# Rework of the input-norm statistics and of the low-half weight split across engines in the GLU phase

A Trainium2 kernel in raw Bass, reviewed for correctness before it was run.

## The reference

~~~python
import jax
import jax.numpy as jnp
from jax import lax
import numpy as np
D_MODEL = 2048
BATCH = 1
SEQ = 256
DEPTH = 1
DEC_BATCH = 1
DEC_SEQ = 32
PAST_LEN = 128
CHUNK = 64
D_CONV = 1024
CONV_WIDTH = 31
N_HEADS = 16
N_KV_HEADS = 4
HEAD_DIM = 64
GROUP = N_HEADS // N_KV_HEADS
D_ATTN = N_HEADS * HEAD_DIM
KV_DIM = N_KV_HEADS * HEAD_DIM
D_MIX = D_CONV + D_ATTN
IN_COLS = 2 * D_CONV + D_ATTN + 2 * KV_DIM
ROT_DIM = HEAD_DIM // 4
ROPE_THETA = 500000.0
WINDOW = 128
WINDOW_CHUNKS = WINDOW // CHUNK
N_MEM = 256
MEM_HEADS = 4
MEM_HEAD_DIM = 128
D_MEM = MEM_HEADS * MEM_HEAD_DIM
PEER_HEADS = 8
N_KEYS = 128
N_EXPERTS = N_KEYS * N_KEYS
PEER_DK = 256
PEER_TOPK = 16
PEER_BLOCK = 256
EPS = 1e-6
NEG = -1e30
kernel_name = "hymba_conformer_swa_peer_stream_step"
def rmsnorm(x, g):
    xf = x.astype(jnp.float32)
    y = xf * lax.rsqrt(jnp.mean(xf * xf, axis=-1, keepdims=True) + EPS)
    return (y * g.astype(jnp.float32)).astype(x.dtype)
def layernorm(x, g, b):
    xf = x.astype(jnp.float32)
    mu = jnp.mean(xf, axis=-1, keepdims=True)
    var = jnp.mean(jnp.square(xf - mu), axis=-1, keepdims=True)
    y = (xf - mu) * lax.rsqrt(var + EPS) * g.astype(jnp.float32) + b.astype(jnp.float32)
    return y.astype(x.dtype)
def partial_rope(x, pos):
    half = ROT_DIM // 2
    inv_freq = jnp.power(jnp.float32(ROPE_THETA), -(2.0 * jnp.arange(half, dtype=jnp.float32)) / ROT_DIM)
    ang = pos.astype(jnp.float32)[:, None] * inv_freq[None, :]
    cos = jnp.cos(ang)[None, :, None, :]
    sin = jnp.sin(ang)[None, :, None, :]
    xr = x[..., :ROT_DIM].astype(jnp.float32)
    x1, x2 = xr[..., :half], xr[..., half:]
    rot = jnp.concatenate([x1 * cos - x2 * sin, x2 * cos + x1 * sin], axis=-1).astype(x.dtype)
    return jnp.concatenate([rot, x[..., ROT_DIM:]], axis=-1)
def sink_gqa_attention(q, k, v, sinks, mask):
    lead = q.shape[:-3]
    tq, hd = q.shape[-3], q.shape[-1]
    qg = q.reshape(lead + (tq, N_KV_HEADS, GROUP, hd))
    s = jnp.einsum('...qkgd,...skd->...kgqs', qg, k).astype(jnp.float32) * (hd ** -0.5)
    if mask is not None:
        s = jnp.where(mask, s, NEG)
    sink = jnp.broadcast_to(sinks.astype(jnp.float32).reshape(N_KV_HEADS, GROUP, 1, 1), s.shape[:-1] + (1,))
    p = jax.nn.softmax(jnp.concatenate([s, sink], axis=-1), axis=-1)[..., :-1]
    o = jnp.einsum('...kgqs,...skd->...qkgd', p.astype(v.dtype), v)
    return o.reshape(lead + (tq, N_HEADS, hd))
def swa_prompt(q, k, v, sinks):
    b, t = q.shape[:2]
    nc = t // CHUNK
    qc = q.reshape(b, nc, CHUNK, N_HEADS, HEAD_DIM)
    def band(a):
        ac = a.reshape(b, nc, CHUNK, N_KV_HEADS, HEAD_DIM)
        ap = jnp.pad(ac, ((0, 0), (WINDOW_CHUNKS, 0), (0, 0), (0, 0), (0, 0)))
        return jnp.concatenate([ap[:, j:j + nc] for j in range(WINDOW_CHUNKS + 1)], axis=2)
    kb, vb = band(k), band(v)
    offs = jnp.repeat(jnp.arange(WINDOW_CHUNKS + 1) - WINDOW_CHUNKS, CHUNK)
    key_chunk = jnp.arange(nc)[:, None] + offs[None, :]
    mask = (key_chunk >= 0)[None, :, None, None, None, :]
    o = sink_gqa_attention(qc, kb, vb, sinks, mask)
    return o.reshape(b, t, D_ATTN)
def conformer_conv(a, hist, dw_w, dw_b, ln_g, ln_b):
    glu = a[..., :D_CONV] * jax.nn.sigmoid(a[..., D_CONV:])
    xin = jnp.concatenate([hist.astype(glu.dtype), glu], axis=1)
    y = lax.conv_general_dilated(xin, dw_w[:, None, :].astype(xin.dtype), window_strides=(1,), padding='VALID',
                                 dimension_numbers=('NWC', 'WIO', 'NWC'), feature_group_count=D_CONV)
    y = jax.nn.silu(layernorm(y + dw_b, ln_g, ln_b))
    return y, xin[:, -(CONV_WIDTH - 1):]
def memory_kv(mem, norm_mem_g, w_ck, w_cv):
    b = mem.shape[0]
    mn = rmsnorm(mem, norm_mem_g)
    mk = (mn @ w_ck).reshape(b, -1, MEM_HEADS, MEM_HEAD_DIM)
    mv = (mn @ w_cv).reshape(b, -1, MEM_HEADS, MEM_HEAD_DIM)
    return mk, mv
def cross_attention(xn, mk, mv, w_cq, w_co):
    b, t = xn.shape[:2]
    q = (xn @ w_cq).reshape(b, t, MEM_HEADS, MEM_HEAD_DIM)
    s = jnp.einsum('bqhd,bshd->bhqs', q, mk).astype(jnp.float32) * (MEM_HEAD_DIM ** -0.5)
    p = jax.nn.softmax(s, axis=-1)
    o = jnp.einsum('bhqs,bshd->bqhd', p.astype(mv.dtype), mv).reshape(b, t, D_MEM)
    return o @ w_co
def peer_ffn(xn, w_q, sub_keys, u, v):
    b, t, d = xn.shape
    n = b * t
    xf = xn.reshape(n, d)
    q = (xf @ w_q).reshape(n, PEER_HEADS, 2, PEER_DK // 2)
    s = jnp.einsum('nhpd,hpkd->nhpk', q, sub_keys).astype(jnp.float32)
    sv, si = lax.top_k(s, PEER_TOPK)
    cand = (sv[:, :, 0, :, None] + sv[:, :, 1, None, :]).reshape(n, PEER_HEADS, PEER_TOPK * PEER_TOPK)
    cidx = (si[:, :, 0, :, None] * N_KEYS + si[:, :, 1, None, :]).reshape(n, PEER_HEADS, PEER_TOPK * PEER_TOPK)
    tv, tsel = lax.top_k(cand, PEER_TOPK)
    eidx = jnp.take_along_axis(cidx, tsel, axis=-1).reshape(n, PEER_HEADS * PEER_TOPK)
    g = jax.nn.softmax(tv, axis=-1).reshape(n, PEER_HEADS * PEER_TOPK).astype(xn.dtype)
    nb = -(-n // PEER_BLOCK)
    pad = nb * PEER_BLOCK - n
    xb = jnp.pad(xf, ((0, pad), (0, 0))).reshape(nb, PEER_BLOCK, d)
    ib = jnp.pad(eidx, ((0, pad), (0, 0))).reshape(nb, PEER_BLOCK, PEER_HEADS * PEER_TOPK)
    gb = jnp.pad(g, ((0, pad), (0, 0))).reshape(nb, PEER_BLOCK, PEER_HEADS * PEER_TOPK)
    def expert_block(args):
        xt, it, gt = args
        act = jax.nn.gelu(jnp.einsum('nd,ned->ne', xt, u[it]), approximate=False) * gt
        return jnp.einsum('ne,ned->nd', act, v[it])
    y = lax.map(expert_block, (xb, ib, gb)).reshape(nb * PEER_BLOCK, d)[:n]
    return y.reshape(b, t, d)
def layer_forward(h, pos, conv_hist, swa_k_hist, swa_v_hist, mem_k, mem_v,
                  norm_mix_g, w_in, conv_dw_w, conv_dw_b, conv_ln_g, conv_ln_b, swa_sinks, w_out,
                  norm_cross_g, w_cq, w_co, norm_ffn_g, peer_wq, peer_subkeys, peer_u, peer_v):
    b, t = h.shape[:2]
    xn = rmsnorm(h, norm_mix_g)
    proj = xn @ w_in
    c0 = 2 * D_CONV
    a = proj[..., :c0]
    q = partial_rope(proj[..., c0:c0 + D_ATTN].reshape(b, t, N_HEADS, HEAD_DIM), pos)
    k = partial_rope(proj[..., c0 + D_ATTN:c0 + D_ATTN + KV_DIM].reshape(b, t, N_KV_HEADS, HEAD_DIM), pos)
    v = proj[..., c0 + D_ATTN + KV_DIM:].reshape(b, t, N_KV_HEADS, HEAD_DIM)
    if conv_hist is None:
        conv_hist = jnp.zeros((b, CONV_WIDTH - 1, D_CONV), dtype=a.dtype)
    conv_out, new_conv = conformer_conv(a, conv_hist, conv_dw_w, conv_dw_b, conv_ln_g, conv_ln_b)
    if swa_k_hist is None:
        attn_out = swa_prompt(q, k, v, swa_sinks)
        new_k, new_v = k[:, -WINDOW:], v[:, -WINDOW:]
    else:
        k_all = jnp.concatenate([swa_k_hist.astype(k.dtype), k], axis=1)
        v_all = jnp.concatenate([swa_v_hist.astype(v.dtype), v], axis=1)
        attn_out = sink_gqa_attention(q, k_all, v_all, swa_sinks, None).reshape(b, t, D_ATTN)
        new_k, new_v = k_all[:, -WINDOW:], v_all[:, -WINDOW:]
    h = h + jnp.concatenate([conv_out, attn_out], axis=-1) @ w_out
    h = h + cross_attention(rmsnorm(h, norm_cross_g), mem_k, mem_v, w_cq, w_co)
    h = h + peer_ffn(rmsnorm(h, norm_ffn_g), peer_wq, peer_subkeys, peer_u, peer_v)
    return h, new_conv, new_k, new_v
def setup_inputs(seed: int = 0) -> dict:
    key = jax.random.key(seed)
    ks = jax.random.split(key, 32)
    def nrm(k, shape, scale):
        return jax.random.normal(k, shape, jnp.float32) * scale
    def gain(k, shape):
        return 1.0 + 0.01 * jax.random.normal(k, shape, jnp.float32)
    return {
        "x_prompt": nrm(ks[0], (BATCH, SEQ, D_MODEL), 1.0),
        "x_sample": nrm(ks[1], (DEC_BATCH, DEC_SEQ, D_MODEL), 1.0),
        "mem_prompt": nrm(ks[2], (BATCH, N_MEM, D_MODEL), 1.0),
        "cache_conv": nrm(ks[3], (DEPTH, DEC_BATCH, CONV_WIDTH - 1, D_CONV), 0.5),
        "cache_swa_k": nrm(ks[4], (DEPTH, DEC_BATCH, WINDOW, N_KV_HEADS, HEAD_DIM), 1.0),
        "cache_swa_v": nrm(ks[5], (DEPTH, DEC_BATCH, WINDOW, N_KV_HEADS, HEAD_DIM), 1.0),
        "cache_mem_k": nrm(ks[6], (DEPTH, DEC_BATCH, N_MEM, MEM_HEADS, MEM_HEAD_DIM), 1.0),
        "cache_mem_v": nrm(ks[7], (DEPTH, DEC_BATCH, N_MEM, MEM_HEADS, MEM_HEAD_DIM), 1.0),
        "norm_mix_g": gain(ks[8], (DEPTH, D_MODEL)),
        "w_in": nrm(ks[9], (DEPTH, D_MODEL, IN_COLS), D_MODEL ** -0.5),
        "conv_dw_w": nrm(ks[10], (DEPTH, CONV_WIDTH, D_CONV), CONV_WIDTH ** -0.5),
        "conv_dw_b": nrm(ks[11], (DEPTH, D_CONV), 0.01),
        "conv_ln_g": gain(ks[12], (DEPTH, D_CONV)),
        "conv_ln_b": nrm(ks[13], (DEPTH, D_CONV), 0.01),
        "swa_sinks": nrm(ks[14], (DEPTH, N_HEADS), 0.5),
        "w_out": nrm(ks[15], (DEPTH, D_MIX, D_MODEL), D_MIX ** -0.5),
        "norm_cross_g": gain(ks[16], (DEPTH, D_MODEL)),
        "norm_mem_g": gain(ks[17], (DEPTH, D_MODEL)),
        "w_cq": nrm(ks[18], (DEPTH, D_MODEL, D_MEM), D_MODEL ** -0.5),
        "w_ck": nrm(ks[19], (DEPTH, D_MODEL, D_MEM), D_MODEL ** -0.5),
        "w_cv": nrm(ks[20], (DEPTH, D_MODEL, D_MEM), D_MODEL ** -0.5),
        "w_co": nrm(ks[21], (DEPTH, D_MEM, D_MODEL), D_MEM ** -0.5),
        "norm_ffn_g": gain(ks[22], (DEPTH, D_MODEL)),
        "peer_wq": nrm(ks[23], (DEPTH, D_MODEL, PEER_HEADS * PEER_DK), D_MODEL ** -0.5),
        "peer_subkeys": nrm(ks[24], (DEPTH, PEER_HEADS, 2, N_KEYS, PEER_DK // 2), (PEER_DK // 2) ** -0.5),
        "peer_u": nrm(ks[25], (DEPTH, N_EXPERTS, D_MODEL), D_MODEL ** -0.5),
        "peer_v": nrm(ks[26], (DEPTH, N_EXPERTS, D_MODEL), PEER_HEADS ** -0.5),
        "norm_final_g": gain(ks[27], (D_MODEL,)),
    }
def reference(x_prompt, x_sample, mem_prompt, cache_conv, cache_swa_k, cache_swa_v, cache_mem_k, cache_mem_v,
              norm_mix_g, w_in, conv_dw_w, conv_dw_b, conv_ln_g, conv_ln_b, swa_sinks, w_out,
              norm_cross_g, norm_mem_g, w_cq, w_ck, w_cv, w_co,
              norm_ffn_g, peer_wq, peer_subkeys, peer_u, peer_v, norm_final_g):
    pos_p = jnp.arange(x_prompt.shape[1], dtype=jnp.int32)
    pos_s = PAST_LEN + jnp.arange(x_sample.shape[1], dtype=jnp.int32)
    hp, hs = x_prompt, x_sample
    conv_p, k_p, v_p, mk_p, mv_p = [], [], [], [], []
    conv_s, k_s, v_s = [], [], []
    for l in range(DEPTH):
        lw = (norm_mix_g[l], w_in[l], conv_dw_w[l], conv_dw_b[l], conv_ln_g[l], conv_ln_b[l], swa_sinks[l], w_out[l],
              norm_cross_g[l], w_cq[l], w_co[l], norm_ffn_g[l], peer_wq[l], peer_subkeys[l], peer_u[l], peer_v[l])
        mk, mv = memory_kv(mem_prompt, norm_mem_g[l], w_ck[l], w_cv[l])
        hp, c_new, k_new, v_new = layer_forward(hp, pos_p, None, None, None, mk, mv, *lw)
        conv_p.append(c_new)
        k_p.append(k_new)
        v_p.append(v_new)
        mk_p.append(mk)
        mv_p.append(mv)
        hs, c_new, k_new, v_new = layer_forward(hs, pos_s, cache_conv[l], cache_swa_k[l], cache_swa_v[l],
                                                cache_mem_k[l], cache_mem_v[l], *lw)
        conv_s.append(c_new)
        k_s.append(k_new)
        v_s.append(v_new)
    y_prompt = rmsnorm(hp, norm_final_g)
    y_sample = rmsnorm(hs, norm_final_g)
    return (y_prompt, y_sample, jnp.stack(conv_p), jnp.stack(k_p), jnp.stack(v_p), jnp.stack(mk_p), jnp.stack(mv_p),
            jnp.stack(conv_s), jnp.stack(k_s), jnp.stack(v_s))
_drawn_inputs = setup_inputs
def setup_inputs(seed=0):
    import zlib
    import numpy as np
    out = dict(_drawn_inputs(seed))
    spreads = {}
    factors = {'norm_mix_g': 4.559,
     'conv_dw_b': 3.139,
     'conv_ln_g': 4.309,
     'conv_ln_b': 4.744,
     'swa_sinks': 64.0,
     'norm_cross_g': 8.0,
     'norm_mem_g': 5.651,
     'norm_ffn_g': 18.333,
     'norm_final_g': 31.669}
    for name, (base, spread) in spreads.items():
        noise = np.random.default_rng([zlib.crc32(name.encode()), seed]).standard_normal(out[name].shape)
        drawn = base * np.exp(spread * noise) if base else spread * noise
        out[name] = jnp.asarray(drawn.astype(out[name].dtype))
    for name, factor in factors.items():
        out[name] = (out[name] * factor).astype(out[name].dtype)
    return out
~~~

## The kernel before

This version passed the check below.

Parts that the change does not touch are left out, as marked.

~~~python
from contextlib import ExitStack, contextmanager
import concourse.bass as bass
import numpy as np
from concourse import mybir
F32 = mybir.dt.float32
F32R = mybir.dt.float32r
U32 = mybir.dt.uint32
ALU = mybir.AluOpType
ACT = mybir.ActivationFunctionType
AX = mybir.AxisListType
ds = bass.ds
P = 128
D = 2048
DT = D // P
NP_, NS = 256, 32
N = NP_ + NS
MEM = 256
CONV = 1024
CT = CONV // P
TAPS = 31
HIST = TAPS - 1
XW = HIST + NP_ + HIST + NS
YW = XW - HIST
S0 = HIST + NP_
HD = 64
CHUNK = 64
WINDOW = 128
PAST = 128
MH = 4
K16 = 16
NKEYS = 128
EPS = 1e-6
LOWEST = -3.0e38
ROT = 16
THETA = 500000.0
GLU0, VKQ0, MEM0, OUT0, CQ0, CO0, PQ0, U0, V0 = 0, 16, 28, 36, 52, 56, 60, 76, 204
SLOTS = V0 + 128
RAW = 4
AHEAD = 2
MEM_K0, MEM_STEP = 0, 4
MEM_PARTS = 8 * DT // MEM_STEP
MEM_TWICE = 12
CONV_VKQ = 3
LN_K0 = 6
SILU_K = {13: (0, 4), 15: (4, 8)}
CONV_HI_K = {14: (0, 2), 16: (2, 4), 17: (4, 6), 18: (6, 8)}
ROPE = (0, 2, 3, 4, 5, 1, 6, 7, 8, 9)
ROPE_EARLY = 5
RSTD = (1, 0, 0, 1, 0)
XROW_IT, HST_IT = 29, 30
CO_NEXT = {8: 2, 11: 3}
NA = 32
NU = NP_ - NA
UNITS, HEADS = 18, 8
GROUP = P // NA
GROUPS = HEADS // GROUP
PICKS_A = GROUPS * K16
SAMPLE_UNIT, SAMPLE_PAIR = 16, 8
PAIR_ORDER = (0, 1, 4, 2, 5, 3, 6, 7, 8)
PICKS = 32
DC = D // 512
PQ_PARTS = {3: (0, 0), 4: (0, 1), 5: (1, 0), 6: (1, 1), 8: (2, 0), 9: (2, 1), 10: (3, 0), 11: (3, 1), 14: (8, 0)}
PQ_TOP, PQ_EXP, PQ_GATES = {6: 0, 11: 1}, {7: 0, 12: 1}, {7: 0, 12: 1}
PQ_PACK = {9: 0, 14: 1}
PQ_SUMS = {12: 8, 13: 8}
PARTS = {4: (8, 1), 8: (9, 0), 12: (9, 1), 16: (4, 0), 20: (4, 1), 24: (5, 0), 28: (5, 1), 31: (10, 0), 35: (10, 1), 38: (11, 0),
         42: (11, 1), 45: (6, 0), 49: (6, 1), 52: (7, 0), 56: (7, 1), 60: (12, 0), 64: (12, 1), 68: (13, 0), 73: (13, 1),
         77: (14, 0), 81: (14, 1), 85: (15, 0), 90: (15, 1), 95: (16, 0), 99: (16, 1), 103: (17, 0), 107: (17, 1)}
TOP = {12: 4, 28: 2, 42: 5, 56: 3, 73: 6, 90: 7, 107: 8}
EXP = {n + 1: p for n, p in TOP.items()}
GATES = {n + 2: p for n, p in TOP.items()}
PACK = {32: 2, 60: 3}
SUM_UNITS = ((1, 1), (1, 2), (1, 3), (0, 1), (1, 4), (1, 5), (0, 2), (0, 3), (1, 6), (1, 7), (0, 4), (0, 5), (0, 6), (0, 7))
SUMS = {1: 6, 2: 6, 3: 4, 5: 6, 6: 5, 7: 5, 15: 5, 17: 5, 19: 6, 31: 4, 32: 4, 33: 4, 36: 4, 37: 4, 39: 4, 40: 4, 41: 4,
        46: 4, 47: 4, 48: 4, 51: 4, 53: 4, 54: 4, 55: 4, 57: 4, 59: 5, 61: 5, 62: 6, 63: 5, 65: 5, 66: 6,
        76: 4, 78: 4, 79: 4, 80: 4, 82: 4, 84: 4, 86: 4, 88: 4, 93: 8, 94: 8, 96: 8, 98: 8}
DOT_SLOTS = list(range(10, 71, 4)) + [78, 82, 86, 90] + list(range(92, 116, 2))
A_DOTS = {n: g for g, n in enumerate(DOT_SLOTS)}
A_GELUS = {24: 0, 40: 1, 56: 2, 72: 3, 92: 4, 100: 5, 108: 6, 116: 7}
A_CHUNK = 4
WRITES = ((1, 0), (1, 1), (1, 2), (1, 3), (0, 0), (0, 1), (1, 4), (1, 5), (0, 2), (0, 3), (1, 6), (1, 7), (0, 4), (0, 5), (0, 6), (0, 7))
A_PICKS = {(1, 2): {2: 0, 4: 1}, (1, 3): {8: 2}, (0, 0): {8: 3}, (0, 1): {0: 4, 12: 5}, (1, 4): {0: 6, 4: 7}, (1, 5): {0: 8, 6: 9},
           (0, 2): {0: 10, 6: 11}, (0, 3): {0: 12, 6: 13}, (1, 6): {0: 14, 6: 15}, (1, 7): {0: 16, 8: 17}, (0, 4): {2: 18, 10: 19},
           (0, 5): {4: 20}, (0, 6): {0: 21, 4: 22, 9: 23, 13: 24}, (0, 7): {0: 25, 3: 26, 8: 27, 13: 28}}
A_CELLS = {(0, 1): 0, (1, 5): 1, (0, 3): 2, (1, 7): 3, (0, 5): 4}
V_DOTS = {2 * n: n for n in range(PICKS)}
V_GELU = 2 * PICKS
V_ADDS = {V_GELU + 1 + 13 * n // 8: n for n in range(PICKS)}
BLK = 8
NBLK = 128 // BLK
C_ID, C_ONE, C_IOTA, C_ROT, C_COS, C_SIN, C_TOK = 0, 128, 256, 384, 512, 800, 1088
C_W = 1091
Q_GMIX, Q_GCROSS, Q_GMEM, Q_GFFN, Q_GFIN, Q_CW, Q_CB, Q_LG, Q_LB, Q_SINK = 0, 16, 32, 48, 64, 80, 328, 336, 344, 352
Q_W = 364
# ... lines 95 to 124 left out
def build(nc, dr):
    swa = swa_units()
    ctx = ExitStack()
    with ctx:
        def sb(where, name, shape, dt=F32):
            return where.enter_context(nc.sbuf_tensor(name, shape, dt))
        def sem(name):
            return ctx.enter_context(nc.semaphore(name))
# ... lines 133 to 251 left out
        acc = ctx.enter_context(nc.psum_tensor("acc", [P, 4, 512], F32))
        mis = ctx.enter_context(nc.psum_tensor("mis", [P, 4, 512], F32))
# ... lines 254 to 258 left out
        spare = hT[:].rearrange("p a n -> p (a n)")
        part3, sres = spare[0:NS, 0:D], spare[0:NS, D:2 * D]
        ssq, sroot, srstd, stmp = sqt[:, 0:16], sqt[:, 16:20], sqt[:, 20:24], sqt[:, 24:28]
        def bcast(ap, n, axis):
            return ap.unsqueeze(axis).broadcast_to(list(ap.shape[:axis]) + [n] + list(ap.shape[axis:]))
        const_in, par_in = sem("const_in"), sem("par_in")
        mem_in = [sem(f"mem_in{n}") for n in range(4)]
        x_in = [sem(f"x_in{n}") for n in range(4)]
        xg_ready = sem("xg_ready")
        mem_sq, mem_ready, mem_stat = sem("mem_sq"), sem("mem_ready"), sem("mem_stat")
        raw_in = [sem(f"raw_in{n}") for n in range(RAW)]
        hi_done, lo_done, slot_used = sem("hi_done"), sem("lo_done"), sem("slot_used")
        acc_free = sem("acc_free")
        split_hi, split_lo = sem("split_hi"), sem("split_lo")
        sq_done, sq_used = sem("sq_done"), sem("sq_used")
        stat_done, root_done, rstd_done = sem("stat_done"), sem("root_done"), sem("rstd_done")
        pool_own, dve_own = sem("pool_own"), sem("dve_own")
        gate_done, sig_done, sgr_done = sem("gate_done"), sem("sig_done"), sem("sgr_done")
        hist_in, cache_in, conv_dve = sem("hist_in"), sem("cache_in"), sem("conv_dve")
        hist_zero, eps_ready, early_out, top_ready = sem("hist_zero"), sem("eps_ready"), sem("early_out"), sem("top_ready")
        vt_done, vt_out = sem("vt_done"), sem("vt_out")
        rot_done, rope_done = sem("rot_done"), sem("rope_done")
        ln_stat, ln_mean, ln_sq, ln_var, ln_root, ln_scaled, silu_done = (
            sem("ln_stat"), sem("ln_mean"), sem("ln_sq"), sem("ln_var"), sem("ln_root"), sem("ln_scaled"), sem("silu_done"))
        sinks_ready, ln_added, ln_used = sem("sinks_ready"), sem("ln_added"), sem("ln_used")
# ... lines 284 to 307 left out
        out_done = sem("out_done")
        def slot_no(base, i, s, stride=4):
            return base + stride * i + s
        def mem_step(part):
# ... lines 312 to 336 left out
        SWA = dict(units=swa, sems=sw, scores=swa_scores, value=swa_value, result=swa_result, scale=HD ** -0.5)
        block = ctx.enter_context(nc.Block())
        @block.sync
        def _(sp):
            sp.dma_start(par[:], dr["par"]).then_inc(par_in, 16)
            for n in range(4):
                sp.dma_start(hT[:, 4 * n:4 * n + 4, :], dr["xT"][:, 4 * n:4 * n + 4, :]).then_inc(x_in[n], 16)
                if n == 0:
                    sp.dma_start(raw[:, 0], dr["w_mix"][0]).then_inc(raw_in[0], 16)
            sp.dma_start(raw[:, 1], dr["w_mix"][1]).then_inc(raw_in[1], 16)
            sp.dma_start(cst[:], dr["cst"]).then_inc(const_in, 16)
            for s in range(2, RAW):
                sp.dma_start(raw[:, s], dr["w_mix"][s]).then_inc(raw_in[s], 16)
            def stream(name, base, start, n_iters):
                with sp.Fori(start, n_iters) as i:
                    for s in range(4):
                        sp.wait_ge(slot_used, slot_no(base, i, s) - RAW + 1)
                        sp.dma_start(raw[:, s], dr[name][4 * i + s]).then_inc(raw_in[s], 16)
            stream("w_mix", GLU0, 1, 5)
            sp.wait_ge(slot_used, VKQ0)
# ... lines 357 to 361 left out
            for b in range(NBLK):
                if b % 4 == 0:
                    sp.wait_ge(slot_used, MEM0 + b // 4 + 1)
                    s = b // 4
                    sp.dma_start(raw[:, s], dr["w_mem"][4 + s]).then_inc(raw_in[s], 16)
                sp.dma_start(dr["G"][b].rearrange("p j n -> p (j n)").rearrange("p (a c) -> p a c", a=4), bcast(zero[:], 4, 1)).then_inc(zero_out, 16)
            sp.dma_start(dr["ha"].rearrange("p j n -> p (j n)").rearrange("p (a c) -> p a c", a=8), bcast(zero[:], 8, 1)).then_inc(zero_out, 16)
# ... lines 369 to 380 left out
            for n in range(120, 128):
                sp.wait_ge(slot_used, U0 + n - RAW + 1)
                sp.dma_start(raw[:, n % 4], dr["u"][n]).then_inc(raw_in[n % 4], 16)
                if n == 121:
                    sp.wait_ge(h_out, 32)
# ... lines 386 to 396 left out
            sp.wait_ge(hst_out, 16)
            def v_iteration(i, last):
                for s in range(16):
                    b = 2 * i + s // 8
                    sp.wait_ge(slot_used, slot_no(V0, i, s, 16) - RAW + 1)
                    sp.dma_start(raw[:, s % 4], dr["v"][16 * i + s]).then_inc(raw_in[s % 4], 16)
                    if last and s >= 8:
                        continue
# ... lines 405 to 427 left out
        def _(act):
            def hi_next(base, i, s, stride=4):
                n = s + AHEAD
                act.wait_ge(raw_in[n % 4], 16 * (base // 4 + (stride // 4) * i + n // 4 + 1))
                act.activation(wh[:, n % 4], raw[:, n % 4], ACT.Copy).then_inc(hi_done, 1)
            def split(dst, src, gain):
                act.activation(dst, src, ACT.Copy, scale=gain).then_inc(split_hi, 1)
            def one(ap):
                return ap.rearrange("p a n -> p (a n)")
            def norm_root(n, src, which, count, cols=N):
                act.wait_ge(which, count)
                if n:
                    act.wait_ge(rstd_done, n)
                act.activation(root[:, 0:cols], src[:, 0:cols], ACT.Sqrt, bias=eps[:, 0:1], scale=1.0 / D).then_inc(root_done, 1)
            act.wait_ge(par_in, 16)
            for t in range(DT):
                if t % 4 == 0:
                    act.wait_ge(x_in[t // 4], 16)
                if t == 4:
                    act.wait_ge(raw_in[0], 16)
                    act.activation(wh[:, 0], raw[:, 0], ACT.Copy).then_inc(hi_done, 1)
                split(xh[:, t, :], hT[:, t, :], par[:, Q_GMIX + t:Q_GMIX + t + 1])
            act.wait_ge(raw_in[1], 16)
            act.activation(wh[:, 1], raw[:, 1], ACT.Copy).then_inc(hi_done, 1)
            def glu_iteration(i, first=False, last=False):
                for s in range(4):
                    if not (last and s >= 4 - AHEAD):
                        hi_next(GLU0, i, s)
                    if last:
                        for t in range(4 * s, 4 * s + 4):
                            act.activation(xg[:, t, :], hT[:, t, :], ACT.Copy, scale=par[:, Q_GMIX + t:Q_GMIX + t + 1]).then_inc(xg_ready, 1)
                    if first and s == 0:
                        act.wait_ge(eps_ready, 1)
                        norm_root(0, mis[:, 2], sq_used, 8)
                    if s % 2 == 0:
                        act.wait_ge(gate_done, 2 * i + s // 2 + 1)
                        act.activation(gsb[:, 1, :], gsb[:, 0, :], ACT.Sigmoid).then_inc(sig_done, 1)
            glu_iteration(0, True)
            with act.Fori(1, 3) as i:
                glu_iteration(i)
            glu_iteration(3, last=True)
            act.wait_ge(lo_done, VKQ0)
            act.sem_inc(hi_done, OUT0 - VKQ0)
            for n in range(4):
                at = slice(4 * n, 4 * n + 4)
                act.wait_ge(mem_in[n], 16)
                act.activation(memsq[:, at, :], memT[:, at, :], ACT.Square).then_inc(mem_sq, 1)
                act.wait_ge(mem_sq, n + 1)
                for m in range(4 * n, 4 * n + 4):
                    ins = act.activation(memT[:, m, :], memT[:, m, :], ACT.Copy, scale=par[:, Q_GMEM + m:Q_GMEM + m + 1])
                ins.then_inc(mem_ready, 1)
            for n, (bank, ln, tiles) in enumerate(((0, P, (0, 2)), (1, P, (2, 3)), (2, CHUNK, (3, 4)), (3, NS, (4, 5)))):
                act.wait_ge(vt_done, 1 + n)
                nt = tiles[1] - tiles[0]
                act.activation(vtok[0:ln, tiles[0]:tiles[1], :],
                               mis[0:ln, bank, 0:256 * nt].rearrange("p (t c) -> p t c", t=nt), ACT.Copy).then_inc(vt_out, 1)
            def attention(A, hooks):
                S, units, n = A["sems"], A["units"], len(A["units"])
                for k in range(n + 4):
                    if k in hooks:
                        hooks[k]()
                    if 0 <= k - 3 < n:
# ... lines 490 to 493 left out
                        R = un["rows"]
                        for m, (a, ln, _) in enumerate(un["pieces"]):
                            last = act.activation(probT[0:ln, 2 * m:2 * m + un["subs"], 0:R],
                                                  mis[0:ln, 2, 256 * m:256 * m + P * un["subs"]].rearrange("p (j r) -> p j r", r=P)[:, :, 0:R], ACT.Copy)
                        last.then_inc(S["turnout"], 1)
                    if 0 <= k - 4 < n:
                        act.wait_ge(S["value"], k - 3)
                        dh, _, src = A["result"](units[k - 4])
                        act.activation(dh, src, ACT.Copy).then_inc(S["valhi"], 1)
                    if k < n:
                        un, r = units[k], k % 2
                        R = un["rows"]
# ... lines 506 to 511 left out
                        if A is SWA:
                            last = act.activation(small[:, r, 8:8 + un["subs"]], small[:, r, 4:4 + un["subs"]], ACT.Exp)
                        last.then_inc(S["prob"], 1)
            def ln_squares():
                act.wait_ge(ln_mean, 2)
                for c in range(4):
                    if c >= 2:
                        act.wait_ge(ln_used, c - 1)
                    act.activation(sqb[:, c % 2], y[:, 2 * c:2 * c + 2, :], ACT.Square).then_inc(ln_sq, 1)
            def ln_rootf():
                act.wait_ge(ln_var, 1)
# ... lines 523 to 528 left out
            def conv_hi(t0, t1):
                for t in range(t0, t1):
                    act.wait_ge(silu_done, t + 1)
                    act.activation(xh[:, t, :], y[:, t, :], ACT.Copy).then_inc(split_hi, 1)
            def mem_root():
                norm_root(1, acc[:, 1], mem_stat, 1, MEM)
# ... lines 535 to 538 left out
            for h in range(2):
                act.wait_ge(vt_done, 5 + h)
                act.activation(mvtok[:, :, 2 * P * h:2 * P * h + 2 * P], mis[:, h, :].rearrange("p (m c) -> p m c", m=2),
                               ACT.Copy).then_inc(vt_out, 1)
            act.wait_ge(split_lo, DT + CT)
            act.wait_ge(slot_used, OUT0)
            act.wait_ge(early_out, 16 * 7)
# ... lines 546 to 550 left out
            def cross_exp(h):
# ... lines 552 to 555 left out
                for t, (rows, src) in enumerate(((P, mis[:, 0, 0:MEM]), (P, mis[:, 0, MEM:2 * MEM]), (NS, sample_bank(h)[0:NS, 0:MEM]))):
                    last = act.activation(cprob[0:rows, r, MEM * t:MEM * t + MEM], src, ACT.Exp, bias=small[0:rows, r, 3 + t:4 + t],
                                          scale=P ** -0.5, accum_out=small[0:rows, r, 6 + t:7 + t])
                last.then_inc(cr["prob"], 1)
            def cross_turnout(h):
                act.wait_ge(cr["turned"], h + 1)
# ... lines 562 to 632 left out
            def gelu_of(it_before):
# ... lines 634 to 636 left out
                act.dma_start(dr["h"][it_before], hbg[:, 4:8, :]).then_inc(h_out, 16)
            def u_iteration(it, gelu=True, hook=None):
                for s in range(4):
                    hi_next(U0, it, s)
# ... lines 641 to 654 left out
            act.sem_inc(gelu_done, 1)
            def row_evac(to, c, count):
                if c == 0:
                    act.wait_ge(xrow_turned, count)
                act.activation(to[:, 512 * c:512 * c + 512], mis[:, c, :], ACT.Copy).then_inc(xrow_out, 1)
            def hst_evac(s):
                if s == 0:
                    act.wait_ge(hst_turned, 1)
                act.activation(hst[0:NS, 512 * s:512 * s + 512], mis[0:NS, s, :], ACT.Copy).then_inc(hst_copied, 1)
            def four_times(count):
                act.wait_ge(xs_ready, count)
                act.activation(xs4[:], bcast(xs[:], P // NS, 2), ACT.Copy).then_inc(xs4_ready, 1)
            def gelu_a(c):
# ... lines 668 to 700 left out
            gelu_of(31)
            def v_iteration(i, last, hook=None):
                for s in range(16):
                    if not (last and s >= 16 - AHEAD):
# ... lines 705 to 724 left out
            final_root(2, NS)
            act.wait_ge(slot_used, V0)
            for n, t in enumerate((1, 0)):
                act.wait_ge(pv_done, n + 1)
                for c in range(DC):
                    act.activation(yout[:, t, 512 * c:512 * c + 512], banks[t][c], ACT.Square,
                                   accum_out=ssq[:, DC * t + c:DC * t + c + 1]).then_inc(fin_sq, 1)
                act.wait_ge(fin_sum, n + 1)
                final_root(t, P)
        @block.vector
        def _(dve):
            own = Own(dve, dve_own)
            def lo_next(base, i, s, stride=4):
                n = s + AHEAD
                dve.wait_ge(hi_done, slot_no(base, i, s, stride) + AHEAD + 1)
                dve.tensor_tensor(wl[:, n % 4], raw[:, n % 4], wh[:, n % 4].bitcast(F32), ALU.subtract).then_inc(lo_done, 1)
            def slot_ready(base, i, s, stride=4):
                dve.wait_ge(slot_used, slot_no(base, i, s, stride) + 1)
            def split(dst, src, gain, hi, count):
                dve.wait_ge(split_hi, count)
                dve.scalar_tensor_tensor(dst, src, gain, hi.bitcast(F32), ALU.mult, ALU.subtract).then_inc(split_lo, 1)
            def one(ap):
                return ap.rearrange("p a n -> p (a n)")
            def norm_recip(n, src, cols=N):
                r, t = rstd[:, RSTD[n], 0:cols], root[:, 0:cols]
                dve.wait_ge(root_done, n + 1)
                own.done(dve.reciprocal(r, t))
                own.wait(0)
# ... lines 753 to 758 left out
                own.wait(0)
                dve.tensor_tensor(r, r, t, ALU.mult).then_inc(rstd_done, 1)
                dve.wait_ge(rstd_done, n + 1)
            dve.sem_inc(acc_free, 4)
            dve.memset(eps[:], EPS).then_inc(eps_ready, 1)
            dve.wait_ge(par_in, 16)
            dve.tensor_scalar(negsink[:], sinks, -1.0, None, ALU.mult).then_inc(sinks_ready, 1)
            for t in range(DT):
                if t == 4:
                    dve.wait_ge(hi_done, 1)
                    dve.tensor_tensor(wl[:, 0], raw[:, 0], wh[:, 0].bitcast(F32), ALU.subtract).then_inc(lo_done, 1)
                split(xl[:, t, :], hT[:, t, :], par[:, Q_GMIX + t:Q_GMIX + t + 1], xh[:, t, :], t + 1)
            dve.wait_ge(hi_done, 2)
            dve.tensor_tensor(wl[:, 1], raw[:, 1], wh[:, 1].bitcast(F32), ALU.subtract).then_inc(lo_done, 1)
            def conv(ct, first, n0, n1):
                for n in range(n0, n1):
                    a = n % 2
# ... lines 776 to 782 left out
                    if n >= 2:
                        own.wait(1)
                    elif not first:
                        dve.wait_ge(conv_dve, ct)
                    if n == 0:
                        own.done(dve.tensor_scalar(cacc[:, 0, :], x, w, par[:, ds(Q_CB + ct, 1)], ALU.mult, ALU.add))
                    elif n == 1:
                        own.done(dve.tensor_scalar(cacc[:, 1, :], x, w, None, ALU.mult))
                    else:
                        own.done(dve.scalar_tensor_tensor(cacc[:, a, :], x, w, cacc[:, a, :], ALU.mult, ALU.add))
            def glu_iteration(i, with_conv, first=False, last=False):
                for s in range(4):
                    if not (last and s >= 4 - AHEAD):
                        lo_next(GLU0, i, s)
                    if first and s == 0:
                        norm_recip(0, mis[:, 2])
                    slot_ready(GLU0, i, s)
                    if s % 2 == 0:
                        if not (first and s == 0):
                            dve.wait_ge(sig_done, 2 * i + s // 2)
                        dve.tensor_tensor(gsb[:, 0, :], acc[:, s, 0:N], rstd[:, 1, :], ALU.mult).then_inc(gate_done, 1)
                        dve.wait_ge(gate_done, 2 * i + s // 2 + 1)
                        dve.sem_inc(acc_free, 1)
                    else:
                        dve.wait_ge(sgr_done, 2 * i + s // 2 + 1)
                        ct = 2 * i + s // 2
                        dve.tensor_tensor(one(glu[:, ds(ct, 1), HIST:HIST + NP_]), acc[:, s, 0:NP_], gsb[:, 2, 0:NP_], ALU.mult)
                        dve.tensor_tensor(one(glu[:, ds(ct, 1), HIST + S0:XW]), acc[:, s, NP_:N], gsb[:, 2, NP_:N], ALU.mult).then_inc(acc_free, 1)
                    if with_conv:
                        conv(i - 1, i == 1, 8 * s, 8 * s + 8)
            dve.wait_ge(const_in, 16)
            glu_iteration(0, False, first=True)
            dve.wait_ge(acc_free, GLU0 + 8)
            dve.wait_ge(hist_zero, 1)
            dve.wait_ge(hist_in, 16)
            glu_iteration(1, True)
            for i in (2, 3):
                dve.wait_ge(acc_free, GLU0 + 4 + 4 * i)
                glu_iteration(i, True, last=i == 3)
            dve.sem_inc(lo_done, OUT0 - VKQ0)
            dve.wait_ge(acc_free, VKQ0 + 4)
            def vkq(n):
                s = n % 4
                slot_ready(VKQ0, 0, n)
                if n < 4:
                    dve.tensor_tensor(kvT[:, s, :], acc[:, s, 0:N], rstd[:, 1, :], ALU.mult).then_inc(acc_free, 1)
                else:
                    for dst, src, r in q_parts(n - 4, acc[:, s, 0:N], rstd[:, 1, :]):
# ... lines 831 to 858 left out
            def attention(A, hooks):
                S, units, n = A["sems"], A["units"], len(A["units"])
                for k in range(n + 4):
                    if k in hooks:
                        hooks[k]()
                    if 0 <= k - 4 < n:
                        dve.wait_ge(S["valhi"], k - 3)
                        dh, dl, src = A["result"](units[k - 4])
                        dve.tensor_tensor(dl, src, dh.bitcast(F32), ALU.subtract).then_inc(S["vallo"], 1)
                    if k < n:
                        un, r = units[k], k % 2
# ... lines 870 to 882 left out
                        else:
                            dve.tensor_scalar(small[0:R, r, 2:2 + m], small[0:R, r, 0:m], -A["scale"], None, ALU.mult).then_inc(S["negmax"], 1)
                    if 0 <= k - 1 < n:
                        un, r = units[k - 1], (k - 1) % 2
# ... lines 887 to 894 left out
                        for j in range(m):
                            p = prob[0:R, (k - 1) % 3, 256 * j:256 * j + un["nk"]]
                            last = dve.tensor_scalar(p, p, small[0:R, r, 10 + j:11 + j], None, ALU.mult)
                        last.then_inc(S["norm"], 1)
            def ln_center():
                dve.wait_ge(ln_stat, 1)
# ... lines 901 to 1027 left out
            def route(un, part):
                S = [stok[:, un, j, :] for j in range(2)]
# ... lines 1030 to 1187 left out
            def act_lo(b, r):
                dve.wait_ge(ah_done, b + 1)
                dve.tensor_tensor(al[:, r], gin[:], ah[:, r].bitcast(F32), ALU.subtract).then_inc(act_ready, 1)
            def pick_add(g):
                dve.wait_ge(pick_in[g % 2], 16 * ((PICKS + g) // 2 + 1))
                if g == 0:
                    dve.wait_ge(sgelu_done, 1)
                    dve.tensor_tensor(asp[:], hs[:, 1, :], gsp[:], ALU.mult).then_inc(sact_ready, 1)
                    dve.wait_ge(sact_ready, 1)
                    dve.tensor_scalar(xrow[:], ring[:, 0, :], asp[:, 0:1], None, ALU.mult).then_inc(vsum_done, 1)
                    return
                dve.wait_ge(vsum_done, g)
# ... lines 1200 to 1214 left out
            def final_rstd(n, rows):
# ... lines 1216 to 1226 left out
                own.wait(0)
            def v_iteration(i, last):
                for s in range(16):
                    if not (last and s >= 16 - AHEAD):
# ... lines 1231 to 1266 left out
        def _(pe):
            def product(out, w, mh, ml, n, before=None, freed=None):
                wr, blocks = w
                for j in range(n):
                    if before:
                        before(j)
                    b = blocks(j)
                    pe.matmul(out, wh[:, wr, b, :], mh(j), start=(j == 0), stop=False)
                    pe.matmul(out, wh[:, wr, b, :], ml(j), start=False, stop=False)
                    ins = pe.matmul(out, wl[:, wr, b, :], mh(j), start=False, stop=(j == n - 1))
                    if freed and j % 4 == 3 and j < n - 1:
                        ins.then_inc(freed, 1)
                return ins
            def slot(base, i, s, mh, ml, cols=N, before=None, stride=4, freed=None):
                g = slot_no(base, i, s, stride)
                pe.wait_ge(lo_done, g + 1)
                pe.wait_ge(acc_free, g + 1)
                product(acc[:, s % 4, 0:cols], (s % 4, lambda j: j), lambda j: mh[:, j, 0:cols], lambda j: ml[:, j, 0:cols],
                        DT, before, freed).then_inc(slot_used, 1)
            def u_slot(i, s, first=False):
                g = slot_no(U0, i, s)
                pe.wait_ge(lo_done, g + 1)
                pe.wait_ge(acc_free, g + 1)
                for j in range(DT):
                    if first:
                        pe.wait_ge(split_lo, 3 * DT + CT + j + 1)
                    pe.matmul(acc[:, s, 0:2 * NU], wh[:, s, j, :], xu[:, j, 0:2 * NU], start=(j == 0), stop=False)
                    ins = pe.matmul(acc[:, s, 0:NU], wl[:, s, j, :], xuh[:, j, :], start=False, stop=(j == DT - 1))
                ins.then_inc(slot_used, 1)
            def squares(n0, bank, cols):
                for c in range(8):
                    n = n0 + c
                    pe.wait_ge(sq_done, n + 1)
                    for j in range(2):
                        ins = pe.matmul(mis[:, bank, 0:cols], ones, sqb[:, n % 2, j, 0:cols], start=(c == 0 and j == 0), stop=(c == 7 and j == 1))
                    ins.then_inc(sq_used, 1)
            slot(GLU0, 0, 0, xh, xl, before=lambda j: pe.wait_ge(split_lo, j + 1))
            pe.wait_ge(const_in, 16)
            squares(0, 2, N)
            for s in range(1, 4):
                slot(GLU0, 0, s, xh, xl)
            with pe.Fori(1, 4) as i:
                for s in range(4):
                    slot(GLU0, i, s, xh, xl)
            for n in range(12):
                pe.wait_ge(raw_in[n % 4], 16 * (VKQ0 // 4 + n // 4 + 1))
                pe.wait_ge(acc_free, VKQ0 + n + 1)
                for j in range(DT):
                    if n == 0 and j % 4 == 0:
                        pe.wait_ge(xg_ready, j + 4)
                    ins = pe.matmul(acc[:, n % 4, 0:N], raw[:, n % 4, j, :], xg[:, j, :], start=(j == 0), stop=(j == DT - 1))
                ins.then_inc(slot_used, 1)
            pe.wait_ge(rstd_done, 1)
            pe.wait_ge(acc_free, VKQ0 + 4 + 12)
            for n, (bank, starts, ln) in enumerate(((0, (0, P), P), (1, (CHUNK,), P), (2, (P + CHUNK,), CHUNK), (3, (NP_,), NS))):
                for a, k0 in enumerate(starts):
# ... lines 1323 to 1348 left out
            def attention(A, hooks, fill):
                S, units, n = A["sems"], A["units"], len(A["units"])
                for k in range(n + 3):
# ... lines 1352 to 1361 left out
                    if 0 <= k - 2 < n:
                        un, r = units[k - 2], (k - 2) % 3
                        R = un["rows"]
# ... lines 1365 to 1383 left out
            def ln_sum():
                pe.wait_ge(rstd_done, 2)
                pe.wait_ge(ln_added, 1)
                pe.matmul(acc[:, 0, 0:N], ones, sqsum[:], start=True, stop=True).then_inc(ln_stat, 1)
            def ln_varf():
                pe.wait_ge(ln_added, 2)
# ... lines 1390 to 1406 left out
            for n in range(MEM_PARTS):
                fill.setdefault(MEM_K0 + mem_step(n), []).append(lambda n=n: mem_part(n // 4, n % 4))
            attention(SWA, {LN_K0 - 1: lambda: pe.wait_ge(rope_done, 10), LN_K0: ln_sum, LN_K0 + 4: ln_varf}, fill)
            pe.wait_ge(acc_free, OUT0 + 4)
            for h in range(2):
# ... lines 1412 to 1514 left out
            def normed(j):
                pe.wait_ge(split_lo, 2 * DT + CT + j + 1)
            def pq(i, first):
                for s in range(4):
                    slot(PQ0, i, s, xh, xl, before=normed if first and s == 0 else None, freed=xn_free if i == 3 and s == 3 else None)
                    if first and s == 0:
                        pe.wait_ge(sq_done, 10)
                        total(2)
                        pe.wait_ge(sk_in, 16)
                    if s > 0:
                        scores(i, s - 1, first)
                if i < 3:
                    scores(i, 3, first)
            def scores(i, s, first):
                pe.wait_ge(acc_free, slot_no(PQ0, i, s) + 5)
                if not (first and s < 2):
# ... lines 1531 to 1571 left out
            pe.wait_ge(hst_copied, 4)
            def v_iteration(i, first=False, last=False):
                for s in range(16):
                    g = slot_no(V0, i, s, 16)
                    begin = first and s == 0
                    r, j = s // 8, s % 8
                    if j == 0:
                        pe.wait_ge(act_ready, 2 * i + r + 1)
                    pe.wait_ge(lo_done, g + 1)
                    end = last and s == 15
                    for t in (1, 0):
# ... lines 1583 to 1590 left out
                        if end and t == 1:
                            ins.then_inc(pv_done, 1)
                    ins.then_inc(pv_done if end else slot_used, 1)
                    if begin:
                        residual()
            v_iteration(0, first=True)
            with pe.Fori(1, NBLK // 2 - 1) as i:
                v_iteration(i)
            v_iteration(NBLK // 2 - 1, last=True)
        @block.gpsimd
        def _(pool):
            own = Own(pool, pool_own)
            def one(ap):
                return ap.rearrange("p a n -> p (a n)")
            pool.wait_ge(par_in, 16)
            pool.memset(glu[:, :, 0:HIST], 0.0).then_inc(hist_zero, 1)
            for n in range(8):
                if n % 2 == 0:
                    pool.wait_ge(x_in[n // 2], 16)
                if n >= 2:
                    pool.wait_ge(sq_used, n - 1)
                src = hT[:, 2 * n:2 * n + 2, :]
                pool.tensor_tensor(sqb[:, n % 2], src, src, ALU.mult).then_inc(sq_done, 1)
            pool.dma_start(glu[:, :, S0:S0 + HIST], dr["cconv"]).then_inc(hist_in, 16)
            with pool.Fori(0, 4) as i:
                for s in range(2):
                    n = 2 * i + s
                    pool.wait_ge(sig_done, n + 1)
                    pool.wait_ge(acc_free, GLU0 + 4 + 2 * n)
                    if s == 0:
                        pool.wait_ge(rstd_done, 1)
                    pool.tensor_tensor(gsb[:, 2, :], gsb[:, 1, :], rstd[:, 1, :], ALU.mult).then_inc(sgr_done, 1)
            pool.wait_ge(acc_free, VKQ0 + 4)
            pool.wait_ge(hist_zero, 1)
            pool.wait_ge(hist_in, 16)
            pool.dma_start(dr["nconv_p"], glu[:, :, NP_:NP_ + HIST]).then_inc(early_out, 16)
            pool.dma_start(dr["nconv_s"], glu[:, :, XW - HIST:XW]).then_inc(early_out, 16)
            for t in range(1, CT - 1):
                pool.wait_ge(conv_dve, t + 1)
                if t > 1:
                    own.wait(0)
                own.done(pool.tensor_tensor(sqsum[:], y[:, 0, :] if t == 1 else sqsum[:], y[:, t, :], ALU.add))
            pool.wait_ge(slot_used, MEM0)
            pool.dma_start(ckT[:], dr["ckT"]).then_inc(cache_in, 16)
# ... lines 1635 to 1685 left out
            pool.wait_ge(slot_used, PQ0)
            pool.wait_ge(rstd_done, 4)
            for a in range(4):
                pool.tensor_tensor(xn[:, 4 * a:4 * a + 4, :], hT[:, 4 * a:4 * a + 4, 0:NP_], bcast(rstd[:, 1, 0:NP_], 4, 1), ALU.mult).then_inc(xn_ready, 1)
            def pick(g):
                k = g % PICKS
# ... lines 1692 to 1709 left out
            def own_hidden(c):
                pool.wait_ge(gelu_a_done, c + 1)
                for g in range(A_CHUNK * c, A_CHUNK * c + A_CHUNK):
                    a, r = g // K16, g % K16
                    pool.indirect_dma_start(own_cells, bass.IndirectOffsetOnAxis(ap=packed[:, 1, a, r:r + 1], axis=0), hs_a[:, 1, g:g + 1],
                                            None).then_inc(h_a_out, 16)
            cells_of = dr["G"].rearrange("b p j n -> (b p j n)").unsqueeze(1)
            def write_cells(t, h):
# ... lines 1718 to 1787 left out
def kernel(x_prompt, x_sample, mem_prompt, cache_conv, cache_swa_k, cache_swa_v, cache_mem_k, cache_mem_v,
# ... lines 1789 to 1831 left out
    dr = {n: nc.dram_tensor("in_" + n, x.shape, F32, kind="ExternalInput").ap() for n, x in host.items()}
    for n, shape in outs.items():
        dr[n] = nc.dram_tensor("out_" + n, shape, F32, kind="ExternalOutput").ap()
    dr["h"] = nc.dram_tensor("h", (32, P, 4, NU), F32, kind="Internal").ap()
    dr["ha"] = nc.dram_tensor("h_own", (P, NKEYS, NA), F32, kind="Internal").ap()
    dr["hst"] = nc.dram_tensor("hst_rows", (NS, D), F32, kind="Internal").ap()
    dr["G"] = nc.dram_tensor("G", (NBLK, P, BLK, NP_), F32, kind="Internal").ap()
# ... lines 1839 to 1852 left out
~~~

## The change

The change lightens the Vector and Tensor engines in the GLU phase. GpSimd now sums the squares of the input into `sqacc`, so the Tensor engine needs two ones-matmuls instead of sixteen, issued just before slot 3. From slot 5 on, GpSimd also computes the low halves `wl` of the odd weight slots and reports them on a new semaphore `odd_lo`. The Vector engine keeps the even slots and adds 2 to `lo_done` for each, so later slot numbering stays the same.

~~~diff
--- before.py
+++ after.py
@@ -267,8 +267,9 @@
         xg_ready = sem("xg_ready")
         mem_sq, mem_ready, mem_stat = sem("mem_sq"), sem("mem_ready"), sem("mem_stat")
         raw_in = [sem(f"raw_in{n}") for n in range(RAW)]
         hi_done, lo_done, slot_used = sem("hi_done"), sem("lo_done"), sem("slot_used")
+        odd_lo = sem("odd_lo")
         acc_free = sem("acc_free")
         split_hi, split_lo = sem("split_hi"), sem("split_lo")
         sq_done, sq_used = sem("sq_done"), sem("sq_used")
         stat_done, root_done, rstd_done = sem("stat_done"), sem("root_done"), sem("rstd_done")
@@ -450,24 +451,26 @@
             act.wait_ge(raw_in[1], 16)
             act.activation(wh[:, 1], raw[:, 1], ACT.Copy).then_inc(hi_done, 1)
             def glu_iteration(i, first=False, last=False):
                 for s in range(4):
-                    if not (last and s >= 4 - AHEAD):
+                    if not (last and s >= 4 - AHEAD) and not (first and s == 1):
                         hi_next(GLU0, i, s)
                     if last:
                         for t in range(4 * s, 4 * s + 4):
                             act.activation(xg[:, t, :], hT[:, t, :], ACT.Copy, scale=par[:, Q_GMIX + t:Q_GMIX + t + 1]).then_inc(xg_ready, 1)
                     if first and s == 0:
+                        hi_next(GLU0, 0, 1)
                         act.wait_ge(eps_ready, 1)
-                        norm_root(0, mis[:, 2], sq_used, 8)
+                        norm_root(0, mis[:, 2], sq_used, 1)
                     if s % 2 == 0:
                         act.wait_ge(gate_done, 2 * i + s // 2 + 1)
                         act.activation(gsb[:, 1, :], gsb[:, 0, :], ACT.Sigmoid).then_inc(sig_done, 1)
             glu_iteration(0, True)
             with act.Fori(1, 3) as i:
                 glu_iteration(i)
             glu_iteration(3, last=True)
             act.wait_ge(lo_done, VKQ0)
+            act.wait_ge(odd_lo, 6)
             act.sem_inc(hi_done, OUT0 - VKQ0)
             for n in range(4):
                 at = slice(4 * n, 4 * n + 4)
                 act.wait_ge(mem_in[n], 16)
@@ -733,12 +736,12 @@
                 final_root(t, P)
         @block.vector
         def _(dve):
             own = Own(dve, dve_own)
-            def lo_next(base, i, s, stride=4):
+            def lo_next(base, i, s, stride=4, count=1):
                 n = s + AHEAD
                 dve.wait_ge(hi_done, slot_no(base, i, s, stride) + AHEAD + 1)
-                dve.tensor_tensor(wl[:, n % 4], raw[:, n % 4], wh[:, n % 4].bitcast(F32), ALU.subtract).then_inc(lo_done, 1)
+                dve.tensor_tensor(wl[:, n % 4], raw[:, n % 4], wh[:, n % 4].bitcast(F32), ALU.subtract).then_inc(lo_done, count)
             def slot_ready(base, i, s, stride=4):
                 dve.wait_ge(slot_used, slot_no(base, i, s, stride) + 1)
             def split(dst, src, gain, hi, count):
                 dve.wait_ge(split_hi, count)
@@ -791,12 +794,14 @@
                     else:
                         own.done(dve.scalar_tensor_tensor(cacc[:, a, :], x, w, cacc[:, a, :], ALU.mult, ALU.add))
             def glu_iteration(i, with_conv, first=False, last=False):
                 for s in range(4):
-                    if not (last and s >= 4 - AHEAD):
-                        lo_next(GLU0, i, s)
                     if first and s == 0:
+                        lo_next(GLU0, 0, 0)
+                        lo_next(GLU0, 0, 1)
                         norm_recip(0, mis[:, 2])
+                    elif s % 2 == 0 and not (last and s >= 4 - AHEAD):
+                        lo_next(GLU0, i, s, count=2)
                     slot_ready(GLU0, i, s)
                     if s % 2 == 0:
                         if not (first and s == 0):
                             dve.wait_ge(sig_done, 2 * i + s // 2)
@@ -1276,11 +1281,14 @@
                     ins = pe.matmul(out, wl[:, wr, b, :], mh(j), start=False, stop=(j == n - 1))
                     if freed and j % 4 == 3 and j < n - 1:
                         ins.then_inc(freed, 1)
                 return ins
-            def slot(base, i, s, mh, ml, cols=N, before=None, stride=4, freed=None):
+            def slot(base, i, s, mh, ml, cols=N, before=None, stride=4, freed=None, odd=False):
                 g = slot_no(base, i, s, stride)
-                pe.wait_ge(lo_done, g + 1)
+                if odd:
+                    pe.wait_ge(odd_lo, 2 * (i - 1) + s // 2 + 1)
+                else:
+                    pe.wait_ge(lo_done, g + 1)
                 pe.wait_ge(acc_free, g + 1)
                 product(acc[:, s % 4, 0:cols], (s % 4, lambda j: j), lambda j: mh[:, j, 0:cols], lambda j: ml[:, j, 0:cols],
                         DT, before, freed).then_inc(slot_used, 1)
             def u_slot(i, s, first=False):
@@ -1292,23 +1300,20 @@
                         pe.wait_ge(split_lo, 3 * DT + CT + j + 1)
                     pe.matmul(acc[:, s, 0:2 * NU], wh[:, s, j, :], xu[:, j, 0:2 * NU], start=(j == 0), stop=False)
                     ins = pe.matmul(acc[:, s, 0:NU], wl[:, s, j, :], xuh[:, j, :], start=False, stop=(j == DT - 1))
                 ins.then_inc(slot_used, 1)
-            def squares(n0, bank, cols):
-                for c in range(8):
-                    n = n0 + c
-                    pe.wait_ge(sq_done, n + 1)
+            slot(GLU0, 0, 0, xh, xl, before=lambda j: pe.wait_ge(split_lo, j + 1))
+            for s in range(1, 4):
+                if s == 3:
+                    pe.wait_ge(const_in, 16)
+                    pe.wait_ge(sq_done, 8)
                     for j in range(2):
-                        ins = pe.matmul(mis[:, bank, 0:cols], ones, sqb[:, n % 2, j, 0:cols], start=(c == 0 and j == 0), stop=(c == 7 and j == 1))
+                        ins = pe.matmul(mis[:, 2, 0:N], ones, sqacc[:, j, :], start=(j == 0), stop=(j == 1))
                     ins.then_inc(sq_used, 1)
-            slot(GLU0, 0, 0, xh, xl, before=lambda j: pe.wait_ge(split_lo, j + 1))
-            pe.wait_ge(const_in, 16)
-            squares(0, 2, N)
-            for s in range(1, 4):
                 slot(GLU0, 0, s, xh, xl)
             with pe.Fori(1, 4) as i:
                 for s in range(4):
-                    slot(GLU0, i, s, xh, xl)
+                    slot(GLU0, i, s, xh, xl, odd=s % 2 == 1)
             for n in range(12):
                 pe.wait_ge(raw_in[n % 4], 16 * (VKQ0 // 4 + n // 4 + 1))
                 pe.wait_ge(acc_free, VKQ0 + n + 1)
                 for j in range(DT):
@@ -1606,21 +1611,27 @@
             pool.memset(glu[:, :, 0:HIST], 0.0).then_inc(hist_zero, 1)
             for n in range(8):
                 if n % 2 == 0:
                     pool.wait_ge(x_in[n // 2], 16)
-                if n >= 2:
-                    pool.wait_ge(sq_used, n - 1)
                 src = hT[:, 2 * n:2 * n + 2, :]
-                pool.tensor_tensor(sqb[:, n % 2], src, src, ALU.mult).then_inc(sq_done, 1)
+                if n == 0:
+                    pool.tensor_tensor(sqacc[:], src, src, ALU.mult).then_inc(sq_done, 1)
+                    continue
+                pool.wait_ge(sq_done, n)
+                own.done(pool.tensor_tensor(sqb[:, 0], src, src, ALU.mult))
+                own.wait(0)
+                pool.tensor_tensor(sqacc[:], sqacc[:], sqb[:, 0], ALU.add).then_inc(sq_done, 1)
             pool.dma_start(glu[:, :, S0:S0 + HIST], dr["cconv"]).then_inc(hist_in, 16)
-            with pool.Fori(0, 4) as i:
-                for s in range(2):
-                    n = 2 * i + s
-                    pool.wait_ge(sig_done, n + 1)
-                    pool.wait_ge(acc_free, GLU0 + 4 + 2 * n)
-                    if s == 0:
-                        pool.wait_ge(rstd_done, 1)
-                    pool.tensor_tensor(gsb[:, 2, :], gsb[:, 1, :], rstd[:, 1, :], ALU.mult).then_inc(sgr_done, 1)
+            for n in range(8):
+                pool.wait_ge(sig_done, n + 1)
+                pool.wait_ge(acc_free, GLU0 + 4 + 2 * n)
+                if n == 0:
+                    pool.wait_ge(rstd_done, 1)
+                pool.tensor_tensor(gsb[:, 2, :], gsb[:, 1, :], rstd[:, 1, :], ALU.mult).then_inc(sgr_done, 1)
+                if 1 <= n < 7:
+                    g = 2 * n + 3
+                    pool.wait_ge(hi_done, GLU0 + g + 1)
+                    pool.tensor_tensor(wl[:, g % 4], raw[:, g % 4], wh[:, g % 4].bitcast(F32), ALU.subtract).then_inc(odd_lo, 1)
             pool.wait_ge(acc_free, VKQ0 + 4)
             pool.wait_ge(hist_zero, 1)
             pool.wait_ge(hist_in, 16)
             pool.dma_start(dr["nconv_p"], glu[:, :, NP_:NP_ + HIST]).then_inc(early_out, 16)
~~~

## The check

The check is the build for the chip, then a run in the instruction-level simulator with its race detector on. The run must end, and the outputs must be finite and agree with the reference within bounds. The ways it can end:

A. it passes
B. a data race: two accesses to the same memory (SBUF, PSUM or DRAM) that nothing orders, a PSUM bank conflict among them
C. a semaphore race: a wait that different increments can meet, or an increment or clear that is not ordered with a wait and can change what the wait sees
D. deadlock or hang: instructions wait on each other for ever, whether the build finds the cycle, the simulator stops, or the run times out
E. NaN or inf turns up in an output or on the way
F. wrong values: finite, but they differ from the reference by more than the check allows
G. a read of memory that was never written or still holds another tile's data, or an access out of bounds
H. the build refuses the kernel: no space, an operand or instruction that the hardware rules do not allow, or a check of the builder such as low-precision accumulation
I. the chip stops the program with an error

## The review, before the run

**`lo_done` totals.** The setup splits give 2 (slots 0 and 1). `lo_next(GLU0, 0, 0)` and `lo_next(GLU0, 0, 1)` bring it to 4. Six calls with `count=2` follow, for slots 4, 6, 8, 10, 12 and 14, ending at 16 = `VKQ0`. PE waits for `g + 1` on even slots: slot 4 needs 5 and finds 4 before its split and 6 after; slot 14 needs 15 and gets 16. No earlier increment can satisfy these waits. The later `sem_inc(lo_done, OUT0 - VKQ0)` follows `slot_ready` for slot 15, so it cannot overtake a split.

**`odd_lo` totals.** Pool runs n = 1..6 with `g = 2 * n + 3`, which is 5, 7, 9, 11, 13, 15. PE waits for `2 * (i - 1) + s // 2 + 1`: 1 and 2 for i=1, up to 5 and 6 for i=3. The values match one to one, and Pool is the only writer.

**`hi_done`.** ACT still produces slots 2, 3, 4, 5 and so on in order; the call for slot 3 only moves earlier. Pool waits for `GLU0 + g + 1`, at most 16. The bulk `sem_inc(hi_done, ...)` could have satisfied a late Pool wait, but `act.wait_ge(odd_lo, 6)` closes that.

**`wl`, `wh`, `raw` reuse.**
- Pool's write of `wl[:, g % 4]` must follow PE's reads for slot g-4. The chain is `slot_used` → SP's load → `raw_in` → ACT's copy → `hi_done` → Pool. For g=5, SP needs `slot_used` ≥ 2.
- In the other direction, SP reloads `raw[1]` for slot 9 only at `slot_used` ≥ 6, after PE passed `odd_lo` ≥ 1. Pool's reads of `raw` and `wh` are therefore finished.
- Slots 17 and 19 of the VKQ phase are covered the same way.

**Deadlock.**
- Start: with `par_in` met, PE finishes slot 2 (`lo_done` ≥ 3), then waits for `sq_done` ≥ 8, which depends only on `x_in` and Pool itself. `sq_used` reaches 1, ACT takes the root and DVE the reciprocal. DVE has already split slots 2 and 3, and ACT copied both before `norm_root`.
- Steady state: Pool's step n waits for ACT's copy of slot 2n+3. That follows sigmoid n and needs slot 2n-1 finished, whose low half came from Pool's step n-2. PE's slot 2n+1 needs Pool's step n-1. All dependencies run backwards in n.
- Last trip: slot 15's copy is at i=3, s=1, which the `last` guard still allows.

**Squares.** `pool.wait_ge(sq_done, n)` orders each add after the previous one and protects `sqb[:, 0]`. `own.wait(0)` orders the product before the add. `sq_done` still ends at 8, so the later wait for 10 keeps its meaning. `sq_used` falls from 8 to 1, and both visible waits were changed or removed. ACT's later writes of `sqb` follow its own wait on `sq_used`, which follows Pool's last add.

**PSUM.** `mis[:, 2]` gets one two-matmul group with a proper start and stop. ACT reads it after `sq_used`, DVE after `root_done`. Running `acc` groups use other banks.

**GLU gate.** Unrolling Pool's loop keeps the same `sig_done`, `acc_free` and `sgr_done` thresholds for n = 0..7.

**Numerics.** The subtraction is unchanged on a different engine. The square sum changes only its addition order. GpSimd touches SBUF alone, as the Trainium skill's PSUM page requires.

**Least trusted.**
- `sqacc` is not declared in the shown code. Its shape, dtype and any overlay with early buffers cannot be read here. An overlay with `gsb` or `cacc` would be harmless, because their first writes follow the norm.
- The increment of 2 attached to a compute instruction has no visible precedent. Other visible counts above 1 are DMA increments of 16 or `sem_inc`. The Trainium skill's overview names 1 as the compute step.
- GpSimd writing `wl`, whose reads through `wh.bitcast(F32)` suggest float32r storage, is also not visible elsewhere.

These are build risks with no contradicting line. Every traced ordering closes.

Chances: A 0.75, B 0.06, C 0.03, D 0.04, E 0.01, F 0.03, G 0.02, H 0.05, I 0.01.

Forecast: A

## The result

The version passed the check. It also gave the right result on a Trainium2 chip.

## An earlier try

An earlier version of this change failed with a semaphore race:

~~~text
SemaphoreRace: Activation (I-792) increments semaphore 118:hi_done from 16 to 36 and is not ordered after Pool (I-11506)'s wait for it >= 16, which can be met by Activation (I-776) (incremented it to 16) and also by this update: on hardware the wait may pass after either.
~~~

From that version to this one:

~~~diff
--- before.py
+++ after.py
@@ -463,18 +463,19 @@
                         norm_root(0, mis[:, 2], sq_used, 1)
                     if s % 2 == 0:
                         act.wait_ge(gate_done, 2 * i + s // 2 + 1)
                         act.activation(gsb[:, 1, :], gsb[:, 0, :], ACT.Sigmoid).then_inc(sig_done, 1)
             glu_iteration(0, True)
             with act.Fori(1, 3) as i:
                 glu_iteration(i)
             glu_iteration(3, last=True)
             act.wait_ge(lo_done, VKQ0)
+            act.wait_ge(odd_lo, 6)
             act.sem_inc(hi_done, OUT0 - VKQ0)
             for n in range(4):
                 at = slice(4 * n, 4 * n + 4)
                 act.wait_ge(mem_in[n], 16)
                 act.activation(memsq[:, at, :], memT[:, at, :], ACT.Square).then_inc(mem_sq, 1)
                 act.wait_ge(mem_sq, n + 1)
                 for m in range(4 * n, 4 * n + 4):
                     ins = act.activation(memT[:, m, :], memT[:, m, :], ACT.Copy, scale=par[:, Q_GMEM + m:Q_GMEM + m + 1])
                 ins.then_inc(mem_ready, 1)
~~~

## Which parts matter

Each of these was run through the same check:

- the change without its part at lines 1310 to 1622 (from `slot(GLU0, i, s, xh, xl)`) of the kernel before: deadlocked ("DeadlockException: Deadlock detected! / simulate(): machine quiescent with 27 timeline(s) still parked — deadlock: /   core 0 I-11437: parked on SemWait { wait: SyncWait { sync_type: semaphore, id: 126, ant_name: Some("sq_used"), wait_mode: sem_ge_imm, wait_value: Some(1), wait_reg: None }, receive_overhead_ns: 35 }")

## Why

The version passes. Two runs decide two of its risky places; the others rest on visible lines.

**The bulk add to `hi_done`.** Pool's last odd split has n = 6, so `g = 2 * n + 3` is 15 and `pool.wait_ge(hi_done, GLU0 + g + 1)` waits for 16. ACT later runs `act.sem_inc(hi_done, OUT0 - VKQ0)`, which adds 20 and takes the count from 16 to 36.

The wait above it, `act.wait_ge(lo_done, VKQ0)`, is met by the Vector split of slot 14 with `count=2`. That split waited only for `hi_done` of 15. So `lo_done` at 16 no longer shows that slot 15 has been split, nor that its high copy has completed.

The earlier try had only that guard and failed: the update "is not ordered after Pool (I-11506)'s wait for it >= 16". `act.wait_ge(odd_lo, 6)` orders it, because Pool adds the sixth count only in the split that follows this wait.

**Squares and `sq_used`.** PE runs slots 0 to 2, then `pe.wait_ge(sq_done, 8)`, and only then increments `sq_used`. The old Pool code waited for `sq_used` of `n - 1` from n = 2 on, because it reused `sqb` by turns.

The run without the part at lines 1310 to 1622 kept that Pool code. Pool's third square stands behind its wait for `sq_used` of 1. PE's increment stands behind its wait for eight squares, when only two exist. The run deadlocked on `sq_used` with `wait_value: Some(1)`. ACT's `norm_root(0, mis[:, 2], sq_used, 1)` waits for the same value, and the report does not name the engine. Its id I-11437 lies near Pool's I-11506 of the earlier try and far from ACT's I-776 and I-792, which points to Pool's wait.

The new squares loop on Pool no longer waits for PE. `pool.wait_ge(sq_done, n)` orders each step after the previous write of `sqacc`, and `own.wait(0)` orders the product before the add.

**Counts of `lo_done`.** Four single increments and six of 2 give 4 + 12 = 16. With the default count the total would be 10, below the 15 that PE waits for at slot 14, and the kernel would hang (not run).

**Counts of `odd_lo`.** Pool adds 1 for slots 5, 7, 9, 11, 13 and 15. PE waits for `2 * (i - 1) + s // 2 + 1`, which is 1 to 6 in the same order. An offset error of one low would let PE read a `wl` slot before its split; one high would stall the last slot (not run).

**Start order on ACT and DVE.** DVE now runs `lo_next(GLU0, 0, 1)` before `norm_recip`, so it needs `hi_done` of 4 before it can raise `gate_done`. ACT therefore runs `hi_next(GLU0, 0, 1)` before `norm_root` and before its wait for `gate_done`. Had the copy of slot 3 stayed at s = 1, ACT would wait for `gate_done` ahead of that copy, and DVE would wait for the copy ahead of its `gate_done` increment (not run).

**Reuse of `wl`, `raw` and `wh`.** Pool writes `wl` for slot g only after ACT's copy, which needs SP's load, which needs `slot_used` of g - 3, so slot g - 4 is finished. SP reloads a `raw` slot that Pool has split only after PE has finished the product that waited for that split.

**What is not settled.** The run with a part left out removed the Pool rework and the `odd` waits together and stopped at the squares, so it says nothing about the `odd` waits alone. The declaration of `sqacc` is not in the printed code; that its shape and storage fit is shown by the runs, not by a printed line.

## On a chip

The version also gave the right result on a Trainium2 chip, so correctness there rests on that run. One right run does not exclude a rare ordering: by the Trainium skill's PSUM page, a sequencer-only semaphore operation may fire while earlier engine work is still in flight, and for the `hi_done` add the evidence is the race detector and the added wait. Whether the change saves time is not shown; the skill's SBUF page says a Vector instruction with two SBUF inputs contends with a GpSimd instruction that reads SBUF, the later one waiting until the earlier has finished, and both kinds occur in this phase.

## The review in hindsight

The review was right. The deciding step was on `hi_done`: "The bulk `sem_inc(hi_done, ...)` could have satisfied a late Pool wait, but `act.wait_ge(odd_lo, 6)` closes that." The earlier try failed at exactly this place for want of that line.

The step could have said why the older guard had stopped working. `act.wait_ge(lo_done, VKQ0)` still reads as "all slots split", but with `count=2` the split of slot 14 completes the count without that of slot 15.

The deadlock step was also sound. "`sq_done` ≥ 8, which depends only on `x_in` and Pool itself" is the property that the run without the Pool part lacked. The review also noted that ACT copied slots 2 and 3 before `norm_root`; the new Vector order needs both copies ahead of ACT's wait for `gate_done`.

Its doubts about an increment of 2, about GpSimd writing `wl` and about the hidden `sqacc` were stated as risks with no contradicting line, and the pass closed them for this kernel.

## What to carry to other kernels

When part of an engine's work moves to another engine, list every bulk semaphore add that relied on the old engine's count as proof that all waits had passed, and check that the new engine's waits cannot also be met by it; ordering it after them, for example by a wait on a count that the new engine adds after them, is one way. A count that now goes up by 2 for one piece of work no longer proves that the second piece is done. When a consumer changes from taking items one by one to waiting for the whole set, check every wait of the producer for the consumer inside that set: left in place, the two wait for each other. Before such a wait is removed, find what now guards the buffer that it guarded; here Pool adds into `sqacc` and orders its reuse of `sqb[:, 0]` by its own waits.
